# A change to a kernel

A Trainium2 kernel in raw Bass. Each change is traced through the code before it is run; then its result is given, and at the end why.

## The inputs

From the reference program:

~~~python
D_MODEL = 1024
BATCH = 1
SEQ = 256
DEPTH = 2
EPS = 1e-6
ROPE_THETA = 10000.0
MIX_WIDTH = 1024
RET_HEADS = 4
RET_HEAD_DIM = 128
RET_WIDTH = RET_HEADS * RET_HEAD_DIM
RET_CHUNK = 128
HGRN_HEADS = 4
HGRN_DK = 128
HGRN_DV = 128
HGRN_WIDTH = HGRN_HEADS * HGRN_DK
HGRN_CHUNK = 64
AB_IN = 4 * RET_WIDTH + 4 * HGRN_WIDTH
SB_HEADS = 4
SB_HEAD_DIM = 128
SB_WIDTH = SB_HEADS * SB_HEAD_DIM
DIFF_HEADS = 4
DIFF_QK_DIM = 64
DIFF_V_DIM = 128
DIFF_WIDTH = DIFF_HEADS * DIFF_V_DIM
CD_IN = 3 * SB_WIDTH + 3 * DIFF_WIDTH
Q_BLOCK = 128
N_GROUPS = 4
EXPERTS_PER_GROUP = 8
N_EXPERTS = N_GROUPS * EXPERTS_PER_GROUP
TOP_K = 2
EXPERT_FF = 512
ROW_BLOCK = 256
kernel_name = "hybrid_ret_hgrn2_stickbreak_diffattn_hiermoe"
F32 = jnp.float32
~~~

The reference program's inputs, by name, type and shape:

~~~text
x: float32 [1, 256, 1024]
positions: int32 [1, 256]
norm_mix: float32 [2, 1024]
norm_ffn: float32 [2, 1024]
w_in_ab: float32 [1, 1024, 4096]
w_out_ab: float32 [1, 1024, 1024]
ret_gnorm: float32 [1, 4, 128]
hgrn_lb_logits: float32 [3, 512]
hgrn_onorm: float32 [1, 4, 128]
w_in_cd: float32 [1, 1024, 3072]
w_out_cd: float32 [1, 1024, 1024]
diff_qnorm: float32 [1, 64]
diff_knorm: float32 [1, 64]
diff_lam_q1: float32 [1, 64]
diff_lam_k1: float32 [1, 64]
diff_lam_q2: float32 [1, 64]
diff_lam_k2: float32 [1, 64]
diff_subln: float32 [1, 128]
router_group_w: float32 [2, 1024, 4]
router_group_b: float32 [2, 4]
router_expert_w: float32 [2, 1024, 32]
router_expert_b: float32 [2, 32]
w_gate: float32 [2, 32, 1024, 512]
w_up: float32 [2, 32, 1024, 512]
w_down: float32 [2, 32, 512, 1024]
~~~

## The kernel

This version passes the check below. Parts that the changes do not touch are left out, as marked.

~~~python
from contextlib import ExitStack
import math
import numpy as np
import concourse.bass as bass
from concourse import mybir
ALU = mybir.AluOpType
ACT = mybir.ActivationFunctionType
F32 = mybir.dt.float32
I32 = mybir.dt.int32
AX = mybir.AxisListType.X
P = 128
SEQ = 256
D = 1024
LOG_EXP = "natural_log_exp_and_others"
TC = SEQ // P
KC = D // P
HEADS = 4
HD = 128
# ... lines 19 to 25 left out
N_EXPERTS = N_GROUPS * PER_GROUP
FF = 512
FC = FF // P
TILE = 4
SLOTS = P // TILE
QUADS = N_EXPERTS // TILE
OVER_ROUNDS = SEQ // SLOTS - 1
# ... lines 33 to 37 left out
UNIT = 4096
HALF = UNIT // 2
# ... lines 40 to 45 left out
PER_QUAD = MATRICES * TILE
QUARTERED = ((0, 0), (QUADS - 1, 2))
# ... lines 48 to 58 left out
TRI = 384
BLOCKS = ((5, 4, 0, 1, 2, 6, 3, 7), (3, 4, 0, 1, 5, 2))
OUT_ORDER = ((0, 1), (1, 0))
OUT_BANK = (4, 0)
X_BANK = (0, 4)
MIX_BANKS = ((0, 2), (6, 6))
TURNED = ((5, 4), (0, 1))
TURN_BANKS = (5, 5, 6, 7)
ROOTS = ((2, 2), (20, 8), (28, 8), (2, 2), (2, 2), (44, 16), (44, 16), (44, 8), (2, 2))
def shape_constants():
# ... lines 69 to 89 left out
    where, at = {}, 0
# ... lines 91 to 101 left out
def build(nc, t, where, const_width, stop_after=4):
    with ExitStack() as ctx:
# ... lines 104 to 116 left out
        psum = ctx.enter_context(nc.psum_tensor("psum", [P, 8, 512], F32))
        arena_w = (WIDE - 1) * UNIT
        taken = {}
        def part(who, width, shape=None, **dims):
# ... lines 121 to 137 left out
        ident, before, from_on = const("ident"), const("before"), const("from_on")
        ones = const("ones")
# ... lines 140 to 171 left out
        sel = sb("sel", [P, TC, P])[:, :, :]
# ... lines 173 to 175 left out
        y_sb = sb("y_sb", [P, D])[:, :]
# ... lines 177 to 183 left out
        xT = mixed[:, 0, :].rearrange("p (c s) -> p c s", c=KC)
        act_h = mixed[:, 1, 0:FF].rearrange("p (c s) -> p c s", c=FC)
        actT = mixed[:, 1, FF:2 * FF].rearrange("p (c s) -> p c s", c=FC)
        rw = sb("rw", [P, 2, KC, 36])
        rb = sb("rb", [P, 2, 36])
        gcol = sb("gcol", [P, 2, KC])
        lbt = sb("lbt", [P, 3, HEADS])
        lbw = sb("lbw", [P, 4, HEADS])
        dg = sb("dg", [P, 2, 64])
# ... lines 193 to 199 stand in the diff
                 "levels_ready", "scores_done", "st_ready", "pv_done", "sq_out", "out_used",
                 "roped", "turned", "turned_sb", "val_ready", "gate_sig", "gated", "mix_turned", "mixT_ready",
                 "out_first", "added", "finished",
                 "stick_abs", "stick_log", "stick_l", "stick_r", "stick_arg", "stick_a",
                 "diff_in", "diff_max", "diff_exp", "diff_a", "diff_turned", "diff_aT", "lam_dot", "lam_exp",
                 "logits_done", "group_max", "group_exp", "top_diff", "top_exp", "picked_ready", "ranks_done",
                 "route_ready", "norm_sq", "root_in", "root_out", "router_ready", "x_turned", "xT_first", "xT_second", "xT_third"]
        S = {n: sem(n) for n in names}
        proj_used = [sem(f"proj_used{i}") for i in range(2)]
# ... lines 209 to 215 stand in the diff
        n_moe = QUADS * PER_QUAD
        in_turn = []
        for l in range(2):
            in_turn += [(l, n, p) for n, p in enumerate(PLACES_IN[l] + PLACES_OUT)]
            in_turn += [(l, UNITS_IN[l] + UNITS_OUT + u, PLACES_MOE[u % len(PLACES_MOE)]) for u in range(n_moe)]
        def unit_base(layer):
            return layer * (UNITS_IN[0] + UNITS_OUT + n_moe)
        def moe_base(layer):
            return unit_base(layer) + UNITS_IN[layer] + UNITS_OUT
        def unit_place(layer, n):
            l, m, place = in_turn[unit_base(layer) + n]
            assert (l, m) == (layer, n)
            return place
        def expert_unit(layer, u):
            return UNITS_IN[layer] + UNITS_OUT + u
        def unit_free(layer, n):
            place = unit_place(layer, n)
            return max((i + 1 for i in range(unit_base(layer) + n) if in_turn[i][2] == place), default=0)
# ... lines 234 to 238 left out
        def slot(layer, n):
            place = unit_place(layer, n)
            return ring[:, place, :] if place < RING else wide[:, (place - RING) * UNIT:(place - RING + 1) * UNIT]
        def group_buffer(b):
            return ring[:, 2 * b:2 * b + 2, :].rearrange("p u (h n) -> p (u h) n", n=HALF)
        def wait_unit(eng, layer, n):
            eng.wait_ge(unit_landed[unit_place(layer, n)], unit_landings(layer, n))
        def and_wait(eng, instruction, signal, value):
            instruction.then_inc(signal, 1)
            eng.wait_ge(signal, value)
        def proj(g):
            return psum[:, 2 * (g % 2):2 * (g % 2) + 2, :]
        def wait_projected(eng, n):
            eng.wait_ge(S["unit_used"], n if n <= UNITS_IN[0] else unit_base(1) + n - UNITS_IN[0])
        def flat(a):
            return a.rearrange("p a b -> p (a b)")
# ... lines 255 to 257 left out
        def _(sp):
            w_in = (t["w_in_ab"], t["w_in_cd"])
            w_out = (t["w_out_ab"], t["w_out_cd"])
            def load_unit(layer, n, dst_cols, src):
                if unit_free(layer, n):
                    sp.wait_ge(S["unit_used"], unit_free(layer, n))
                sp.dma_start(dst_cols(slot(layer, n)), src).then_inc(unit_landed[unit_place(layer, n)], 16)
# ... lines 265 to 271 stand in the diff
                              src.rearrange("p e c n -> p e (c n)"))
                else:
                    src = t[w][layer, quad * TILE + j].rearrange("(p c) n -> p (c n)", c=rows)
                    load_unit(layer, expert_unit(layer, u), lambda s: s, src)
            def group_source(layer, quad, j):
                w, rows = (("w_gate", KC), ("w_up", KC), ("w_down", FC))[j // 2]
                part_ = slice((j % 2) * (rows // 2), (j % 2 + 1) * (rows // 2))
                src = t[w][layer, bass.ds(quad * TILE, TILE)].rearrange("e (p c) n -> p e c n", c=rows)[:, :, part_, :]
                return src.rearrange("p e c n -> p e (c n)")
            x_in = t["x"].rearrange("b (c p) d -> p (b c) d", p=P)
            sp.dma_start(x[:, 0, :], x_in[:, 0, :]).then_inc(S["x_first_landed"], 16)
            sp.dma_start(consts[:, 0:FIRST_CONSTS], t["consts"][:, 0:FIRST_CONSTS]).then_inc(S["first_landed"], 16)
            sp.dma_start(x[:, 1, :], x_in[:, 1, :]).then_inc(S["x_second_landed"], 16)
            def load_in(layer, n):
                b = BLOCKS[layer][n]
                src = w_in[layer][0].rearrange("(c p) n -> p c n", p=P)[:, :, b * 512:(b + 1) * 512]
                load_unit(layer, n, lambda s: s.rearrange("p (c n) -> p c n", c=KC), src)
            load_in(0, 0)
            with nc.allow_non_contiguous_dma("small tables"):
                sp.dma_start(pos_i[:, :], t["positions"].rearrange("b (c p) -> p (b c)", p=P)).then_inc(S["pos_landed"], 16)
                sp.dma_start(consts[:, FIRST_CONSTS:], t["consts"][:, FIRST_CONSTS:KEPT_CONSTS]).then_inc(S["consts_landed"], 16)
                sp.dma_start(lbt[:, :, :], t["hgrn_lb_logits"].rearrange("r (h p) -> p r h", p=P)).then_inc(S["lb_landed"], 16)
# ... lines 294 to 296 left out
                sp.dma_start(masks0, t["consts"][:, KEPT_CONSTS:LAYER1_CONSTS]).then_inc(S["masks0_landed"], 16)
# ... lines 298 to 314 left out
                for dst, src in small_loads:
                    sp.dma_start(dst, src).then_inc(S["small_landed"], 16)
            assert len(small_loads) == N_SMALL
            for layer in range(2):
                base = unit_base(layer)
# ... lines 320 to 326 stand in the diff
                    sp.wait_ge(S["unit_used"], last_use(0, RING + WIDE - 1))
                sp.dma_start(gain[:, :], t["norm_ffn"][layer:layer + 1, :].broadcast_to([P, D])).then_inc(S["gain_landed"], 16)
                for n in range(UNITS_OUT):
                    rows = slice(512 * OUT_ORDER[layer][n], 512 * (OUT_ORDER[layer][n] + 1))
                    src = w_out[layer][0, rows, :].rearrange("(c p) n -> p c n", p=P)
                    load_unit(layer, UNITS_IN[layer] + n, lambda s: s.rearrange("p (c n) -> p c n", c=4), src)
# ... lines 333 to 335 left out
                sp.wait_ge(S["gated"], 2 * (layer + 1))
                for u in range(4, 10):
                    load_expert_unit(layer, u)
                sp.wait_ge(S["logits_done"], layer + 1)
                sp.wait_ge(S["normed"], TC * (layer + 1))
                for u in range(10, n_moe):
                    load_expert_unit(layer, u)
                sp.wait_ge(S["route_ready"], layer + 1)
                count = sp.value_load(over_i[0:1, layer:layer + 1], min_val=0, max_val=SEQ)
                with sp.If(count > SLOTS):
                    sp.wait_ge(S["unit_used"], mb + n_moe)
                    m = M[layer]
                    def over_group(n, quad, j):
                        if not (isinstance(n, int) and n == 0 and j < OVER_BUFFERS):
                            sp.wait_ge(m["used"], n * GROUPS + (j + 1 - OVER_BUFFERS))
                        sp.dma_start(group_buffer(j % OVER_BUFFERS), group_source(layer, quad, j)).then_inc(
# ... lines 352 to 354 left out
                    with sp.Fori(1, QUADS) as i:
                        for j in range(GROUPS):
                            over_group(i, i, j)
                    with sp.Fori(1, OVER_ROUNDS) as r:
                        with sp.Fori(0, QUADS) as i:
                            for j in range(GROUPS):
                                over_group(r * QUADS + i, i, j)
                    sp.wait_ge(m["used"], OVER_ROUNDS * QUADS * GROUPS)
# ... lines 363 to 372 stand in the diff
                eng.wait_ge(S["unit_used"], i * PER_QUAD + (moe_base(layer) + matrices * TILE))
            else:
                eng.wait_ge(M[layer]["used"], (rnd - 1) * (QUADS * GROUPS) + i * GROUPS + 2 * matrices)
        def keep_busy(pe, times, bank, left, right):
            for _ in range(times):
                pe.matmul(psum[:, bank, 0:SEQ], left, right, start=True, stop=True, skip_group_check=True)
        def start_sums(pe, layer, banks):
            pe.wait_ge(M[layer]["y_ready"], 2)
# ... lines 381 to 388 stand in the diff
        def moe_pe(pe, layer, over, rnd):
# ... lines 390 to 402 stand in the diff
                        halfway()
                    b = (2 * matrix + j) % OVER_BUFFERS
                    pe.wait_ge(over_landed[layer, b], (((rnd - 1) * QUADS + i) * (GROUPS // OVER_BUFFERS)
                                                       + ((2 * matrix + j) // OVER_BUFFERS + 1)) * 16)
                    w = group_buffer(b).rearrange("p e (c n) -> p e c n", n=width)
                    for k in range(rows // 2):
                        c = j * (rows // 2) + k
                        for n in range(width // 512):
                            for e in range(TILE):
                                slots = slice(e * SLOTS, (e + 1) * SLOTS)
# ... lines 413 to 428 stand in the diff
                        for e in range(TILE):
                            if not quartered and c == 0 and n == 0:
                                wait_unit(pe, layer, units[e])
                            slots = slice(e * SLOTS, (e + 1) * SLOTS)
                            unit, at = (units[c // per], (e * per + c % per) * width) if quartered else (units[e], c * width)
                            mm = pe.matmul(psum[slots, out + n, :], inp[:, c, slots],
                                           slot(layer, unit)[:, at + 512 * n:at + 512 * (n + 1)],
                                           start=c == 0, stop=c == rows - 1)
                            if not quartered and c == rows - 1 and n == width // 512 - 1:
                                mm.then_inc(S["unit_used"], 1)
                    if quartered and (c + 1) % per == 0:
                        mm.then_inc(S["unit_used"], 1)
            pe.wait_ge(m["sel_ready"], n17 + 1)
            if over:
# ... lines 443 to 459 stand in the diff
                pe.wait_ge(m["act_ready"], n16 + i + 1)
                for c in range(FC):
                    pe.transpose(psum[:, GATE, c * P:(c + 1) * P], act_h[:, c, :], ident)
                for tc in range(TC):
                    mm = pe.transpose(psum[:, UP, tc * P:(tc + 1) * P], selw[:, tc, :], ident)
                mm.then_inc(m["turned"], 1)
                pe.wait_ge(m["actT_ready"], n16 + i + 1)
                pe.wait_ge(m["xT_ready"], (n17 + i) * 2 + 4)
                matrix(i, 2, YB, actT, FC, D)
            if over:
                with pe.Fori(0, QUADS) as i:
                    quad(i)
            else:
                for i in range(QUADS):
# ... lines 474 to 510 stand in the diff
        def moe_dve(dve, layer, over, rnd, after_one_hots=None):
            m = M[layer]
            n17, n16 = rnd * (QUADS + 1), rnd * QUADS
            STEPS = 1
            by_slot = lambda a: a.rearrange("p c (e s) -> p c e s", e=TILE)
            each_slot = const("iota").unsqueeze(1).unsqueeze(1).broadcast_to([P, TC, TILE, SLOTS])
            def of_quad(table, quad):
                return table[:, :, bass.ds(quad * TILE, TILE)].unsqueeze(3).broadcast_to([P, TC, TILE, SLOTS])
            def placed(dst, quad):
                steps["n"] += 1
                nc.vector.tensor_tensor(by_slot(dst), each_slot, of_quad(rank, quad), ALU.is_equal).then_inc(m["placed"], 1)
                dve.wait_ge(m["placed"], steps["base"] + steps["n"])
            def one_hots(quad):
                placed(sel, quad)
                nc.vector.tensor_tensor(sel, sel, small[:, 2:4].unsqueeze(2).broadcast_to([P, TC, P]),
                                        ALU.mult).then_inc(m["sel_ready"], 1)
            def weighted(quad):
                placed(selw, quad)
                return nc.vector.tensor_tensor(by_slot(selw), by_slot(selw), of_quad(wtab, quad), ALU.mult)
            steps = {"base": n17 * 2, "n": 0}
            if after_one_hots is None:
                dve.wait_ge(m["gathered"], n17 * 2)
            one_hots(0)
# ... lines 534 to 540 stand in the diff
                one_hots(i + 1)
                dve.wait_ge(m["sig_ready"], n16 + i + 1)
                turn(nc.vector.tensor_tensor(sig, psum[:, GATE, :], sig, ALU.mult))
                assert turn.n == STEPS
                wait_matrices(dve, layer, rnd, i, 2)
                nc.vector.tensor_tensor(act_h.rearrange("p c s -> p s c"), psum[:, UP, :].rearrange("p (s c) -> p s c", c=FC),
# ... lines 547 to 559 stand in the diff
            roots_asked.append((col, count))
            instruction.then_inc(S["root_in"], 1)
            dve.wait_ge(S["root_out"], len(roots_asked))
            v, y, z = small[:, col:col + count], small[:, 64:64 + count], small[:, 80:80 + count]
            turn(nc.vector.tensor_tensor(z, y, y, ALU.mult))
            turn(nc.vector.tensor_tensor(z, z, v, ALU.mult))
            turn(nc.vector.tensor_scalar(z, z, -0.5, 1.5, ALU.mult, ALU.add))
# ... lines 567 to 572 left out
            turn(nc.scalar.activation(y, small[:, col:col + count], ACT.Ln))
            nc.scalar.activation(y, y, ACT.Exp, scale=-0.5).then_inc(S["root_out"], 1)
        def square(act, n, tc):
            if n % 2 == 1:
                act.wait_ge(S["added"], (n - 1) + tc + 1)
# ... lines 578 to 597 stand in the diff
        def gained(dve, layer, tc, a, b):
# ... lines 599 to 611 stand in the diff
                dve.wait_ge(S["first_landed"], 16)
            dve.wait_ge(S["x_start_turned"], TC * layer + 1)
            gained(dve, layer, 0, 0, KC).then_inc(S["hT_first"], 1)
            dve.wait_ge(S["x_start_turned"], TC * layer + 2)
            gained(dve, layer, 1, KC // 2, KC).then_inc(S["hT_third"], 1)
            norm_root(dve, turn, 2 * layer)
            for tc in range(TC):
                r = nc.vector.tensor_scalar(diag[:, tc, :], ident, small[:, 2 + tc:3 + tc], None, ALU.mult)
# ... lines 620 to 627 left out
        def turn_x(pe, layer, tc):
            pe.wait_ge(S["added"], TC * layer + tc + 1)
            for c in range(KC):
                mm = pe.transpose(psum[:, X_BANK[layer] + 2 * tc + c // 4, (c % 4) * P:(c % 4 + 1) * P],
                                  x[:, tc, c * P:(c + 1) * P], ident)
            mm.then_inc(S["x_turned"], 1)
# ... lines 634 to 637 left out
        def turn_mixed(pe, layer, half):
            for tc in range(TC):
                for c in range(4):
                    from_c = 4 * OUT_ORDER[layer][half] + c
                    mm = pe.transpose(psum[:, MIX_BANKS[layer][half] + c // 2, (c % 2) * SEQ + tc * P:(c % 2) * SEQ + (tc + 1) * P],
                                      mixed[:, tc, from_c * P:(from_c + 1) * P], ident)
            mm.then_inc(S["mix_turned"], 1)
# ... lines 645 to 650 left out
        def _(pe):
            def project(layer, n, meanwhile=None):
                g = (0, UNITS_IN[0])[layer] + n
                wait_unit(pe, layer, n)
                if g >= 2:
                    pe.wait_ge(proj_used[g % 2], g // 2)
                w = slot(layer, n).rearrange("p (c n) -> p c n", c=KC)
                banks = proj(g)
                turned = BLOCKS[layer][n] in TURNED[layer]
                for m in range(HEADS if turned else TC):
                    for c in range(KC):
                        if turned:
                            mm = pe.matmul(banks[:, m // 2, (m % 2) * SEQ:(m % 2 + 1) * SEQ],
                                           w[:, c, m * P:(m + 1) * P], hT[:, c, :], start=c == 0, stop=c == KC - 1)
                        else:
                            mm = pe.matmul(banks[:, m, :], hT[:, c, m * P:(m + 1) * P], w[:, c, :],
                                           start=c == 0, stop=c == KC - 1)
                        for step in (meanwhile or {}).get(m * KC + c + 1, ()):
                            step()
                mm.then_inc(S["unit_used"], 1)
            def wait_hT(layer, first):
# ... lines 672 to 676 left out
            def inverse_row(layer):
                if layer == 0:
                    pe.wait_ge(S["consts_landed"], 16)
                pe.wait_ge(S["diag_ready"], layer + 1)
                pe.matmul(psum[:, 5, 0:SEQ], ones[:, 0:P], flat(diag), start=True, stop=True).then_inc(S["row_done"], 1)
# ... lines 682 to 684 left out
            def attend(bank, hd, s, v):
                cols = slice(hd * HD, (hd + 1) * HD)
                pe.matmul(psum[:, bank, cols], s[:, 0:P], v[:, 0, cols], start=True, stop=True)
                pe.matmul(psum[:, bank + 1, cols], s[:, P:SEQ], v[:, 0, cols], start=True, stop=False)
                mm = pe.matmul(psum[:, bank + 1, cols], s[:, SEQ:TRI], v[:, 1, cols], start=False, stop=True)
                mm.then_inc(S["pv_done"], 1)
            def turn_roped(col):
                for hd in range(HEADS):
                    for tc in range(TC):
                        mm = pe.transpose(psum[:, 6 + hd // 2, (hd % 2) * SEQ + tc * P:(hd % 2) * SEQ + (tc + 1) * P],
                                          mixed[:, tc, col + hd * HD:col + (hd + 1) * HD], ident)
                mm.then_inc(S["turned"], 1)
            def turn_half(layer, half):
                pe.wait_ge(S["gated"], 2 * layer + half + 1)
                if layer == 0:
                    pe.wait_ge(proj_used[half], 4)
# ... lines 701 to 705 left out
            def project_out(layer, meanwhile):
                for half in range(2):
                    pe.wait_ge(S["mixT_ready"], 2 * layer + half + 1)
                    wait_unit(pe, layer, UNITS_IN[layer] + half)
                    w = slot(layer, UNITS_IN[layer] + half).rearrange("p (c n) -> p c n", c=4)
                    for tc in range(TC):
                        for c in range(4):
                            for n in range(2):
                                mm = pe.matmul(psum[:, OUT_BANK[layer] + 2 * tc + n, :], mixT(half)[:, c, tc * P:(tc + 1) * P],
# ... lines 715 to 720 left out
                        if half == 1 and tc == 0:
                            mm.then_inc(S["out_first"], 1)
                    mm.then_inc(S["unit_used"], 1)
            def route_and_experts(layer):
                def logits(tc):
                    for c in range(KC):
                        mm = pe.matmul(psum[:, 4, tc * 36:(tc + 1) * 36], hT[:, c, tc * P:(tc + 1) * P],
# ... lines 728 to 742 left out
                mm = pe.matmul(psum[:, 5, 32:64], ones[:, 0:P], picked[:, 0, :], start=False, stop=True, skip_group_check=True)
                mm.then_inc(S["ranks_done"], 1)
                pe.matmul(psum[:, 4, 0:32], ones[:, 0:P], picked[:, 0, :], start=True, stop=False)
                mm = pe.matmul(psum[:, 4, 0:32], ones[:, 0:P], picked[:, 1, :], start=False, stop=True)
                mm.then_inc(S["ranks_done"], 1)
                moe_pe(pe, layer, 0, 0)
            pe.wait_ge(S["filler_ready"], 1)
            keep_busy(pe, 7, 0, spread[:, 0, :], flat(spread))
            pe.wait_ge(S["first_landed"], 16)
# ... lines 752 to 763 left out
            def scores_hgrn(hd):
                pe.wait_ge(S["near_ready"], 1)
                bank = next_scores()
                def at(t):
# ... lines 768 to 772 left out
                for width, x_level in reversed(list(zip(LEVELS, levels))):
                    for lo in range(0, SEQ, 2 * width):
                        mid = lo + width
                        cols = at(mid) if width < P else P
                        mm = pe.matmul(psum[lo % P:lo % P + width, bank, cols:cols + width], x_level[:, hd, lo:mid],
                                       x_level[:, hd, mid:mid + width], start=True, stop=True, skip_group_check=True)
                mm.then_inc(S["scores_done"], 1)
            def scores_ret(hd):
                bank = next_scores()
                causal(bank, qT[:, hd, :], kT[:, hd, :]).then_inc(S["scores_done"], 1)
# ... lines 783 to 805 left out
            project(0, 6)
            pe.wait_ge(S["val_ready"], 2)
            pe.wait_ge(S["st_ready"], 2 * HEADS)
            for hd in range(HEADS):
                attend(4, hd, st2[:, hd, :], val2)
            project(0, 7, {8: (lambda: turn_half(0, 0),)})
# ... lines 812 to 819 stand in the diff
                    pe.wait_ge(S["stick_abs"], hd)
                else:
                    pe.wait_ge(S["turned_sb"], 5)
                    pe.wait_ge(proj_used[0], 6)
                causal(4, qT[:, hd, :], kT[:, hd, :]).then_inc(S["scores_done"], 1)
            def stick_sums(hd):
# ... lines 826 to 832 left out
                mm = pe.matmul(psum[:, 5, SEQ:TRI], from_on, sbl[:, SEQ:TRI], start=True, stop=True, skip_group_check=True)
                mm.then_inc(S["stick_r"], 1)
            def diff_scores(hd):
# ... lines 836 to 839 left out
                for part_ in range(2):
                    rows = slice(64 * part_, 64 * part_ + 64)
                    pe.matmul(psum[:, 6 + part_, 0:P], q2T[rows, hd, 0:P], k2T[rows, hd, 0:P], start=True, stop=True)
                    mm = pe.matmul(psum[:, 6 + part_, P:TRI], q2T[rows, hd, P:SEQ], k2T[rows, hd, :], start=True, stop=True)
                mm.then_inc(S["scores_done"], 1)
            def diff_turn(hd):
# ... lines 846 to 853 left out
                pe.transpose(psum[:, TURN_BANKS[hd], SEQ:TRI], a[:, SEQ:TRI], ident).then_inc(S["diff_turned"], 1)
# ... lines 855 to 866 left out
                turn_roped(0)
            def turn_keys():
                pe.wait_ge(S["turned_sb"], 3)
                pe.wait_ge(S["roped"], 4)
# ... lines 871 to 877 stand in the diff
                           32: (then(diff_turn, 0),)})
            project(1, 4, {2: (then(diff_scores, 3), then(diff_turn, 1)), 4: (then(stick_scores, 0),),
                           8: (then(diff_turn, 2),),
                           12: (then(stick_sums, 0), then(stick_scores, 1), then(diff_turn, 3))})
            project(1, 5, {2: (then(stick_sums, 1), then(stick_scores, 2)), 4: (diff_attend,),
                           8: (then(stick_sums, 2), then(stick_scores, 3)), 12: (then(turn_half, 1, 0),)})
# ... lines 884 to 888 left out
        def _(act):
# ... lines 890 to 896 left out
            def keep_turned(dst, n):
                act.wait_ge(S["turned"], n)
                nc.scalar.copy(dst.rearrange("p (b a) t -> p b (a t)", b=2), psum[:, 6:8, :]).then_inc(S["turned_sb"], 1)
            def keep_first_half(layer):
                act.wait_ge(S["mix_turned"], 2 * layer + 1)
                keep_mixT(layer, 0, nc.scalar.copy).then_inc(S["mixT_ready"], 1)
            def finish_mixer(layer):
# ... lines 904 to 906 left out
                keep_xT(layer, 0, slice(0, 2), nc.scalar.copy).then_inc(S["xT_first"], 1)
                square(act, 2 * layer + 1, 1)
                act.wait_ge(S["x_turned"], TC * layer + 2)
                keep_xT(layer, 1, slice(0, 1), nc.scalar.copy).then_inc(S["xT_second"], 1)
# ... lines 911 to 922 left out
            def keep_values(dst, g, ready):
                wait_projected(act, g + 1)
                scaled(flat(dst), g, ACT.Copy).then_inc(S["val_ready"], 1)
                act.wait_ge(S["val_ready"], ready)
                nc.scalar.copy(small[0:1, 61:62], small[0:1, 60:61]).then_inc(proj_used[g % 2], 1)
            nc.scalar.preload_act_table_set(LOG_EXP)
            act.wait_ge(S["first_landed"], 16)
# ... lines 930 to 944 left out
            nc.scalar.activation(flat(near_q), tmp, ACT.Exp).then_inc(S["mid_exp"], 1)
            for i, x_level in enumerate(levels):
                act.wait_ge(S["level_in"], i + 1)
                nc.scalar.activation(flat(x_level), flat(x_level), ACT.Exp).then_inc(S["level_exp"], 1)
            act.wait_ge(S["q_scaled"], 1)
            nc.scalar.activation(flat(q2T), flat(qT), ACT.Sigmoid).then_inc(S["q_sig"], 1)
# ... lines 951 to 956 left out
            nc.scalar.activation(tmp, flat(psum[:, 6:8, :]), ACT.Square).then_inc(S["sq_out"], 1)
            take_root(act, turn)
            wait_projected(act, 7)
            scaled(flat(kT), 6, ACT.Sigmoid).then_inc(S["gate_sig"], 1)
            nc.scalar.preload_act_table_set(LOG_EXP)
            act.wait_ge(S["pv_done"], 2 * HEADS)
            nc.scalar.activation(tmp, flat(psum[:, 4:6, :]), ACT.Square).then_inc(S["sq_out"], 1)
# ... lines 964 to 966 left out
            scaled(flat(qT), 7, ACT.Sigmoid).then_inc(S["gate_sig"], 1)
# ... lines 968 to 975 left out
            def keep_keys():
                wait_projected(act, 12)
                nc.scalar.copy(flat(kT), flat(proj(11))).then_inc(S["turned_sb"], 1)
                act.wait_ge(S["turned_sb"], 5)
                nc.scalar.copy(small[0:1, 61:62], small[0:1, 60:61]).then_inc(proj_used[1], 1)
# ... lines 981 to 992 left out
            def diff_exp(hd):
                act.wait_ge(S["diff_max"], hd + 1)
                s = dss[:, hd % 2]
                at = 16 * (hd % 2)
# ... lines 997 to 1002 left out
            def diff_keep(hd):
                act.wait_ge(S["diff_turned"], hd + 1)
                nc.scalar.copy(diff_aT[:, hd, :], psum[:, TURN_BANKS[hd], 0:TRI]).then_inc(S["diff_aT"], 1)
# ... lines 1006 to 1027 left out
            nc.scalar.activation(tmp1, flat(psum[:, 0:2, :]), ACT.Square).then_inc(S["sq_out"], 1)
# ... lines 1029 to 1039 left out
        def _(pool):
            nc.gpsimd.memset(flat(spread), 0.0).then_inc(S["filler_ready"], 1)
            for layer in range(2):
                pool.wait_ge(S["gain_landed"], 16 * (layer + 1))
                for tc in range(TC):
                    pool.wait_ge(S["added"], 2 * layer + tc + 1)
                    nc.gpsimd.tensor_tensor(
                        h[:, tc].rearrange("p c q -> p q c"), x[:, tc, :].rearrange("p (q c) -> p q c", c=KC),
                        gain[:, :].rearrange("p (q c) -> p q c", c=KC), ALU.mult).then_inc(S["normed"], 1)
                pool.wait_ge(S["normed"], TC * (layer + 1))
                nc.gpsimd.memset(small[:, 62 + layer:63 + layer], 0.0).then_inc(S["gain_used"], 1)
        @block.vector
        def _(dve):
# ... lines 1053 to 1072 left out
            def rope_by_head(src, dst, width, cols, t1, t2):
                half = width // 2
# ... lines 1075 to 1089 left out
            def route(layer):
                def r3(at, n):
                    return rt[:, at:at + TC * n].rearrange("p (c n) -> p c n", c=TC)
                def over(a, n):
# ... lines 1094 to 1171 left out
                        V.tensor_scalar(rank[:, :, :], rank[:, :, :], -float(SLOTS), None, ALU.add).then_inc(m["round_done"], 1)
# ... lines 1173 to 1208 left out
            for hd in range(HEADS):
                cols = slice(hd * SEQ, (hd + 1) * SEQ)
# ... lines 1211 to 1254 left out
            def silu_gate(g, dst):
                dve.wait_ge(S["gate_sig"], g - 5)
                for tc in range(TC):
                    part_ = dst[:, tc * 512:(tc + 1) * 512]
# ... lines 1259 to 1342 left out
            def diff_in(hd):
# ... lines 1344 to 1348 left out
                at = 8 + 16 * (hd % 2)
                V.tensor_reduce(small[:, at:at + 2], s[:, :, 0:P], AX, ALU.min)
                V.tensor_reduce(small[:, at + 2:at + 4], s[:, :, P:TRI], AX, ALU.min).then_inc(S["diff_max"], 1)
            def diff_out(hd):
# ... lines 1353 to 1356 left out
                at = 12 + 16 * (hd % 2)
# ... lines 1358 to 1431 left out
~~~

## The check

Each version is built for the chip and then run in the instruction-level simulator with its race detector on. The run must end, and the outputs must be finite and agree with the reference within bounds. A version can fail by a data race, a semaphore race, a deadlock, NaN or inf, wrong values, a read of memory that it has not written, or a refusal by the build. The simulator fills memory that was never written with NaN and refuses most reads of bytes that still belong to an earlier tile.

## Change 1, to the kernel above

~~~diff
--- before.py
+++ after.py
@@ -193,7 +193,7 @@
         dlam = sb("dlam", [P, 4, 64])
         subln = sb("subln", [P, HD])
         over_i = sb("over_i", [P, 2], I32)
-        names = ["small_landed", "x_first_landed", "x_second_landed", "first_landed", "pos_landed", "lb_landed", "masks0_landed", "masks_landed", "consts_landed", "filler_ready", "gain_landed", "gain_used", "unit_used", "stored",
+        names = ["small_landed", "gather_begun", "xT_begun", "half_landed", "x_first_landed", "x_second_landed", "first_landed", "pos_landed", "lb_landed", "masks0_landed", "masks_landed", "consts_landed", "filler_ready", "gain_landed", "gain_used", "unit_used", "stored",
                  "act_turn", "dve_turn", "rope_args", "rope_ready", "pos_ready",
                  "squares", "normed", "x_start_turned", "hT_first", "hT_second", "hT_third", "diag_ready", "row_done", "f_scaled", "q_scaled", "lb_in", "lb_exp",
                  "f_sig", "f_ready", "f_log", "cum_ready", "q_sig", "mid_in", "mid_exp", "level_in", "level_exp", "near_ready",
@@ -209,7 +209,7 @@
         unit_landed = [sem(f"unit_landed{i}") for i in range(RING + WIDE)]
         over_landed = {(l, i): sem(f"over{l}_landed{i}") for l in range(2) for i in range(OVER_BUFFERS)}
         MOE_NAMES = ["sel_ready", "gathered", "xT_ready", "sig_ready", "act_ready",
-                     "turned", "actT_ready", "y_ready", "spread_first", "spread_second", "round_done",
+                     "turned", "actT_ready", "y_ready", "y_half", "spread_done", "round_done",
                      "turn", "used", "placed"]
         M = {l: {n: sem(f"moe{l}_{n}") for n in MOE_NAMES} for l in range(2)}
         block = ctx.enter_context(nc.Block())
@@ -265,7 +265,14 @@
             def load_expert_unit(layer, u):
                 quad, matrix, j = u // PER_QUAD, u // TILE % MATRICES, u % TILE
                 w, rows = (("w_gate", KC), ("w_up", KC), ("w_down", FC))[matrix]
-                if (quad, matrix) in QUARTERED:
+                if u == n_moe - 1:
+                    src = t["w_down"][layer, quad * TILE:(quad + 1) * TILE].rearrange("e (p c) n -> p e c n", c=rows)[:, :, rows - 1, :]
+                    n = expert_unit(layer, u)
+                    by_half = slot(layer, n).rearrange("p (b e n) -> p b e n", b=2, e=TILE)
+                    sp.wait_ge(S["unit_used"], unit_free(layer, n))
+                    for b, signal in enumerate((S["half_landed"], unit_landed[unit_place(layer, n)])):
+                        sp.dma_start(by_half[:, b], src[:, :, b * 512:(b + 1) * 512]).then_inc(signal, 16)
+                elif (quad, matrix) in QUARTERED:
                     part_ = slice(j * (rows // 4), (j + 1) * (rows // 4))
                     src = t[w][layer, quad * TILE:(quad + 1) * TILE].rearrange("e (p c) n -> p e c n", c=rows)[:, :, part_, :]
                     load_unit(layer, expert_unit(layer, u), lambda s: s.rearrange("p (e n) -> p e n", e=TILE),
@@ -320,7 +327,7 @@
                 for n in range(4 if layer == 0 else 0, UNITS_IN[layer]):
                     load_in(layer, n)
                 if layer == 1:
-                    sp.wait_ge(S["finished"], TC)
+                    sp.wait_ge(S["finished"], 2 * TC)
                     sp.dma_start(masks1, t["consts"][:, LAYER1_CONSTS:]).then_inc(S["masks_landed"], 16)
                 if layer == 1:
                     sp.wait_ge(S["gain_used"], 1)
@@ -363,10 +370,12 @@
                 with sp.Else():
                     sp.nop()
             out = t["out"].rearrange("b (c p) d -> p (b c) d", p=P)
-            for tc in range(TC):
-                sp.wait_ge(S["finished"], TC + tc + 1)
-                sp.dma_start(out[:, tc, :], x[:, tc, :]).then_inc(S["stored"], 16)
-            sp.wait_ge(S["stored"], 16 * TC)
+            for b in range(2):
+                for tc in range(TC):
+                    cols = slice(b * 512, (b + 1) * 512)
+                    sp.wait_ge(S["finished"], 4 + 2 * b + tc + 1)
+                    sp.dma_start(out[:, tc, cols], x[:, tc, cols]).then_inc(S["stored"], 16)
+            sp.wait_ge(S["stored"], 16 * 2 * TC)
         ACC, GATE, UP, YB = 0, 4, 5, 6
         def wait_matrices(eng, layer, rnd, i, matrices):
             if isinstance(rnd, int):
@@ -381,8 +390,8 @@
             for b in banks:
                 pe.matmul(psum[:, ACC + b, :], spread[:, 0, :], y_sb[:, 0:512], start=True, stop=False,
                           skip_group_check=True)
-        def spread_back(pe, tc):
-            for n in range(2):
+        def spread_back(pe, tc, halves=(0, 1)):
+            for n in halves:
                 mm = pe.matmul(psum[:, ACC + 2 * tc + n, :], spread[:, tc, :], y_sb[:, 512 * n:512 * (n + 1)],
                                start=False, stop=False, skip_group_check=True)
             return mm
@@ -390,13 +399,18 @@
             m = M[layer]
             n17, n16 = rnd * (QUADS + 1), rnd * QUADS
             mb = moe_base(layer)
+            def gather_chunks(a, b, bank=None):
+                for c in range(a, b):
+                    for tc in range(TC):
+                        mm = pe.matmul(psum[:, YB + c // 4 if bank is None else bank, (c % 4) * P:(c % 4 + 1) * P], h[:, tc, c, :],
+                                       sel[:, tc, :], start=tc == 0, stop=tc == TC - 1)
+                return mm
             def gather(chunks=KC // 2):
                 for half in range(2):
-                    for c in range(4 * half, 4 * half + chunks):
-                        for tc in range(TC):
-                            mm = pe.matmul(psum[:, YB + half, (c % 4) * P:(c % 4 + 1) * P], h[:, tc, c, :],
-                                           sel[:, tc, :], start=tc == 0, stop=tc == TC - 1)
-                    mm.then_inc(m["gathered"], 1)
+                    gather_chunks(4 * half, 4 * half + chunks).then_inc(m["gathered"], 1)
+            def gather_rest():
+                gather_chunks(4, 8).then_inc(m["gathered"], 1)
+                pe.wait_ge(m["xT_ready"], 1)
             def over_matrix(i, matrix, out, inp, rows, width, halfway):
                 for j in range(2):
                     if j == 1:
@@ -413,16 +427,18 @@
                                 mm = pe.matmul(psum[slots, out + n, :], inp[:, c, slots], w[:, e, k, 512 * n:512 * (n + 1)],
                                                start=c == 0, stop=c == rows - 1)
                     mm.then_inc(m["used"], 1)
-            def matrix(i, matrix, out, inp, rows, width, halfway=lambda: None, only_last=False):
+            def matrix(i, matrix, out, inp, rows, width, halfway=lambda: None, quarterway=lambda: None):
                 if over:
                     return over_matrix(i, matrix, out, inp, rows, width, halfway)
                 units = [expert_unit(layer, i * PER_QUAD + matrix * TILE + j) for j in range(TILE)]
                 quartered = (i, matrix) in QUARTERED
                 per = rows // 4
                 last = (i, matrix) == (QUADS - 1, 2)
-                for c in range(rows - per if last else 0, rows) if only_last else range(rows - per if last else rows):
+                for c in range(rows - per if last else rows):
                     if c == rows // 2:
                         halfway()
+                    if c == rows // 4:
+                        quarterway()
                     if quartered and c % per == 0:
                         wait_unit(pe, layer, units[c // per])
                     for n in range(width // 512):
@@ -443,17 +459,28 @@
                 pe.wait_ge(m["y_ready"], 2 * (n16 + 1))
             else:
                 pe.wait_ge(S["normed"], TC * (layer + 1))
-            gather()
             count = None
-            if not over:
+            if over:
+                gather()
+            else:
+                gather_chunks(0, 2, YB + 1).then_inc(S["gather_begun"], 1)
+                gather_chunks(2, 4).then_inc(m["gathered"], 1)
                 pe.wait_ge(S["route_ready"], layer + 1)
                 count = pe.value_load(over_i[0:1, layer:layer + 1], min_val=0, max_val=SEQ)
             def quad(i, last=False):
-                pe.wait_ge(m["xT_ready"], (n17 + i) * 2 + 1)
-                matrix(i, 0, GATE, xT, KC, FF, halfway=lambda: pe.wait_ge(m["xT_ready"], (n17 + i) * 2 + 2))
+                first = not over and i == 0
+                if first:
+                    pe.wait_ge(S["xT_begun"], layer + 1)
+                else:
+                    pe.wait_ge(m["xT_ready"], (n17 + i) * 2 + 1)
+                matrix(i, 0, GATE, xT, KC, FF, halfway=lambda: pe.wait_ge(m["xT_ready"], (n17 + i) * 2 + 2),
+                       quarterway=gather_rest if first else lambda: None)
                 pe.wait_ge(m["y_ready"], 2 * (n16 + i + 1))
                 for tc in range(TC):
                     spread_back(pe, tc)
+                if not last:
+                    up_and_down(i)
+            def up_and_down(i, last=False):
                 matrix(i, 1, UP, xT, KC, FF)
                 pe.wait_ge(m["sel_ready"], n17 + i + 2)
                 gather(1 if last else KC // 2)
@@ -474,37 +501,74 @@
                     quad(i, last=i == QUADS - 1)
             if over:
                 return
-            def last_quarter():
-                keep_busy(pe, 3, UP, ident, ones)
-                matrix(QUADS - 1, 2, YB, actT, FC, D, only_last=True)
+            def last_half(n):
+                if n == 0:
+                    pe.wait_ge(S["half_landed"], 16 * (layer + 1))
+                else:
+                    wait_unit(pe, layer, expert_unit(layer, n_moe - 1))
+                for e in range(TILE):
+                    slots = slice(e * SLOTS, (e + 1) * SLOTS)
+                    at = n * HALF + e * 512
+                    mm = pe.matmul(psum[slots, YB + n, :], actT[:, FC - 1, slots],
+                                   slot(layer, expert_unit(layer, n_moe - 1))[:, at:at + 512], start=False, stop=True)
+                return mm
+            def spread_half(n, tc):
+                spread_back(pe, tc, (n,)).then_inc(m["spread_done"], 1)
+            y_all = 2 * (QUADS + 1)
             with pe.If(count > SLOTS):
-                last_quarter()
+                up_and_down(QUADS - 1, last=True)
+                last_half(0).then_inc(m["y_half"], 1)
+                last_half(1).then_inc(S["unit_used"], 1)
                 with pe.Fori(0, OVER_ROUNDS) as r:
                     moe_pe(pe, layer, 1, r + 1)
-                pe.wait_ge(m["y_ready"], 2 * (QUADS * (OVER_ROUNDS + 1) + 1))
+                pe.wait_ge(m["y_ready"], 2 * QUADS * OVER_ROUNDS + y_all)
+                for n in range(2):
+                    for tc in range(TC):
+                        spread_half(n, tc)
             with pe.Else():
-                last_quarter()
-                pe.wait_ge(m["y_ready"], 2 * (QUADS + 1))
-            for tc, signal in enumerate(("spread_first", "spread_second")):
-                spread_back(pe, tc).then_inc(m[signal], 1)
+                up_and_down(QUADS - 1, last=True)
+                keep_busy(pe, 3, UP, ident, ones)
+                last_half(0).then_inc(m["y_half"], 1)
+                pe.wait_ge(m["y_ready"], y_all - 1)
+                for tc in range(TC):
+                    spread_half(0, tc)
+                last_half(1).then_inc(S["unit_used"], 1)
+                pe.wait_ge(m["y_ready"], y_all)
+                for tc in range(TC):
+                    spread_half(1, tc)
         def moe_act(act, layer, over, rnd):
             m = M[layer]
             n17, n16 = rnd * (QUADS + 1), rnd * QUADS
-            def keep_gathered(gathers):
-                for half in range(2):
+            def keep_gathered(gathers, first=False):
+                if first:
+                    act.wait_ge(S["gather_begun"], layer + 1)
+                    nc.scalar.copy(xT[:, 0:2, :], psum[:, YB + 1, 0:2 * P].rearrange("p (c s) -> p c s", s=P)).then_inc(S["xT_begun"], 1)
+                    act.wait_ge(m["gathered"], 1)
+                    nc.scalar.copy(xT[:, 2:4, :], psum[:, YB, 2 * P:4 * P].rearrange("p (c s) -> p c s", s=P)).then_inc(m["xT_ready"], 1)
+                for half in range(1 if first else 0, 2):
                     act.wait_ge(m["gathered"], gathers * 2 + (half - 1))
                     nc.scalar.copy(xT[:, 4 * half:4 * half + 4, :],
                                    psum[:, YB + half, :].rearrange("p (c s) -> p c s", s=P)).then_inc(m["xT_ready"], 1)
-            keep_gathered(n17 + 1)
-            with act.Fori(0, QUADS) as i:
+            def act_quad(i, last=False):
                 wait_matrices(act, layer, rnd, i, 1)
                 nc.scalar.activation(sig, psum[:, GATE, :], ACT.Sigmoid).then_inc(m["sig_ready"], 1)
                 keep_gathered(i + (n17 + 2))
                 act.wait_ge(m["turned"], n16 + i + 1)
                 nc.scalar.copy(actT, psum[:, GATE, :].rearrange("p (c s) -> p c s", c=FC))
                 nc.scalar.copy(spread, psum[:, UP, 0:TC * P].rearrange("p (c s) -> p c s", c=TC)).then_inc(m["actT_ready"], 1)
-                wait_matrices(act, layer, rnd, i, 3)
+                if last:
+                    act.wait_ge(m["y_half"], 1)
+                else:
+                    wait_matrices(act, layer, rnd, i, 3)
                 nc.scalar.copy(y_sb[:, 0:512], psum[:, YB, :]).then_inc(m["y_ready"], 1)
+                if last:
+                    wait_matrices(act, layer, rnd, i, 3)
+                    nc.scalar.copy(y_sb[:, 512:1024], psum[:, YB + 1, :]).then_inc(m["y_ready"], 1)
+            keep_gathered(n17 + 1, first=not over)
+            with act.Fori(0, QUADS if over else QUADS - 1) as i:
+                act_quad(i)
+            if not over:
+                act_quad(QUADS - 1, last=True)
         def clear_outputs(layer):
             nc.vector.memset(y_sb, 0.0).then_inc(M[layer]["y_ready"], 1)
             nc.vector.memset(flat(spread), 0.0).then_inc(M[layer]["y_ready"], 1)
@@ -534,7 +598,7 @@
             if after_one_hots is not None:
                 after_one_hots(layer)
             weighted(0)
-            with dve.Fori(0, QUADS) as i:
+            def dve_quad(i, last=False):
                 turn = InTurn(dve, m["turn"], (n16 + i) * STEPS)
                 steps.update(base=i * 2 + (n17 + 1) * 2, n=0)
                 dve.wait_ge(m["gathered"], i * 2 + (n17 + 1) * 2)
@@ -547,13 +611,19 @@
                                         sig.rearrange("p (s c) -> p s c", c=FC), ALU.mult).then_inc(m["act_ready"], 1)
                 dve.wait_ge(m["turned"], n16 + i + 1)
                 weighted(i + 1)
-                wait_matrices(dve, layer, rnd, i, 3)
-                nc.vector.tensor_copy(y_sb[:, 512:1024], psum[:, YB + 1, :]).then_inc(m["y_ready"], 1)
+                if not last:
+                    wait_matrices(dve, layer, rnd, i, 3)
+                    nc.vector.tensor_copy(y_sb[:, 512:1024], psum[:, YB + 1, :]).then_inc(m["y_ready"], 1)
+            with dve.Fori(0, QUADS if over else QUADS - 1) as i:
+                dve_quad(i)
+            if not over:
+                dve_quad(QUADS - 1, last=True)
         def add_experts(dve, layer):
-            for tc, signal in enumerate(("spread_first", "spread_second")):
-                dve.wait_ge(M[layer][signal], 1)
-                nc.vector.tensor_tensor(x[:, tc, :], x[:, tc, :], flat(psum[:, ACC + 2 * tc:ACC + 2 * tc + 2, :]),
-                                        ALU.add).then_inc(S["finished"], 1)
+            for n in range(2):
+                for tc in range(TC):
+                    part_ = x[:, tc, 512 * n:512 * (n + 1)]
+                    dve.wait_ge(M[layer]["spread_done"], 2 * n + tc + 1)
+                    nc.vector.tensor_tensor(part_, part_, psum[:, ACC + 2 * tc + n, :], ALU.add).then_inc(S["finished"], 1)
         roots_asked, roots_taken = [], []
         def inverse_root(dve, instruction, turn, col, count):
             assert ROOTS[len(roots_asked)] == (col, count)
@@ -578,20 +648,21 @@
             elif n == 0:
                 act.wait_ge(S[("x_first_landed", "x_second_landed")[tc]], 16)
             else:
-                act.wait_ge(S["finished"], tc + 1)
+                act.wait_ge(S["finished"], TC + tc + 1)
             nc.scalar.activation(mixed[:, tc, :], x[:, tc, :], ACT.Square,
                                  accum_out=small[:, tc:tc + 1]).then_inc(S["squares"], 1)
         def norm_root(dve, turn, n):
             dve.wait_ge(S["squares"], TC * (n + 1))
             inverse_root(dve, nc.vector.tensor_scalar(small[:, 2:4], small[:, 0:2], 1.0 / D, EPS, ALU.mult, ALU.add), turn, 2, 2)
         def turn_x_start(pe, layer, tc):
-            if layer == 0:
-                pe.wait_ge(S[("x_first_landed", "x_second_landed")[tc]], 16)
-            else:
-                pe.wait_ge(S["finished"], tc + 1)
-            for c in range(KC):
-                mm = pe.transpose(psum[:, 4 + 2 * tc + c // 4, (c % 4) * P:(c % 4 + 1) * P],
-                                  x[:, tc, c * P:(c + 1) * P], ident)
+            for half in range(2):
+                if layer == 0:
+                    pe.wait_ge(S[("x_first_landed", "x_second_landed")[tc]], 16)
+                else:
+                    pe.wait_ge(S["finished"], 2 * half + tc + 1)
+                for c in range(4 * half, 4 * half + 4):
+                    mm = pe.transpose(psum[:, 4 + 2 * tc + half, (c % 4) * P:(c % 4 + 1) * P],
+                                      x[:, tc, c * P:(c + 1) * P], ident)
             mm.then_inc(S["x_start_turned"], 1)
         def start_chunks(tc, a, b):
             return psum[:, 4 + 2 * tc:6 + 2 * tc, :].rearrange("p b (c t) -> p (b c) t", t=P)[:, a:b]
@@ -599,13 +670,15 @@
             return nc.vector.tensor_tensor(hT[:, a:b, tc * P:(tc + 1) * P], start_chunks(tc, a, b),
                                            gain_cols[:, layer, a:b].unsqueeze(2).broadcast_to([P, b - a, P]), ALU.mult)
         def begin_act(act, turn, layer):
-            for tc in range(TC):
+            for tc in range(TC if layer == 0 else 1):
                 square(act, 2 * layer, tc)
             act.wait_ge(S["x_start_turned"], TC * layer + 2)
             for c in range(KC // 2):
                 r = nc.scalar.activation(hT[:, c, P:SEQ], start_chunks(1, c, c + 1)[:, 0, :], ACT.Copy,
                                          scale=gain_cols[:, layer, c:c + 1])
             r.then_inc(S["hT_second"], 1)
+            if layer == 1:
+                square(act, 2, 1)
             take_root(act, turn)
         def begin_dve(dve, turn, layer):
             if layer == 0:
@@ -812,8 +885,7 @@
             pe.wait_ge(S["out_used"], 2)
             project_out(0, {(0, 0, 3): (lambda: turn_half(0, 1),)})
             route_and_experts(0)
-            for tc in range(TC):
-                turn_x_start(pe, 1, tc)
+            turn_x_start(pe, 1, 0)
             wait_hT(1, True)
             def stick_scores(hd):
                 if hd >= 1:
@@ -871,7 +943,7 @@
                 turn_roped(GROUP_W)
             def then(f, *args):
                 return lambda: f(*args)
-            project(1, 0, {8: (then(wait_hT, 1, False),), 12: (then(inverse_row, 1),)})
+            project(1, 0, {2: (then(turn_x_start, pe, 1, 1),), 8: (then(wait_hT, 1, False),), 12: (then(inverse_row, 1),)})
             project(1, 1, {16: (turn_queries,)})
             project(1, 2, {32: (turn_keys,)})
             project(1, 3, {8: (then(diff_scores, 0),), 16: (then(diff_scores, 1),), 24: (then(diff_scores, 2),),
~~~

### Trace

1. Hunks, in order.
- Names: adds `gather_begun`, `xT_begun`, `half_landed`. Per layer, `spread_first/second` become `y_half`, `spread_done`.
- `load_expert_unit`: the last unit is loaded as two column halves.
- masks1 waits for `finished` 4. Output leaves in four DMAs.
- PE: `spread_back` takes halves, `gather_chunks` and `gather_rest` split the first gather over banks 6 and 7, and `matrix` gains `quarterway`.
- PE: the last quad's up and down matrices move into If/Else, with `last_half` and `spread_half`.
- ACT: split first copy. The last quad is peeled and ACT makes both y copies.
- DVE: last quad peeled, no y copy there. `add_experts` works on four half rows.
- Layer start: `turn_x_start` in halves, the tc=1 part inside `project(1, 0)`. The second square comes later on ACT.

2. Semaphore budget: three new global names. The per-layer list stays at 14, since two names replace two. The printed names make about 90 global, plus 28 per-layer and the ring ones, under the 256 on the core, of which some are reserved.

3. Last unit load. Source after `[:, :, rows - 1, :]` is [128, 4, 1024] and each half is [128, 4, 512]. The slot viewed `p (b e n)` is 2·4·512 = 4096, so the shapes match. `last_half` reads `n * HALF + e * 512` with HALF 2048, the same layout. Chunk 3 of w_down goes with `actT[:, FC - 1]`. `half_landed` gets 16 per layer and is awaited at 16, then 32. The slot's own semaphore still gets exactly 16, so later `unit_landings` hold. Two DMAs in flight never share a semaphore here. Both halves sit behind the `unit_free` wait.

4. `unit_used` for the last matrix: `range(rows - per)` gives c = 0, 1, 2 and three increments; `last_half(1)` gives the fourth, in both branches. The total reaches mb + n_moe, which SP's overflow path and ACT's `wait_matrices(..., 3)` (7·12 + mb + 12) need.

5. First gather. PE writes chunks 0, 1 to bank 7 columns 0:256 (`gather_begun`), then chunks 2, 3 to bank 6 columns 256:512 (`gathered` 1). ACT copies bank 7 into xT 0:2 (`xT_begun`), then bank 6 `2 * P:4 * P` into xT 2:4 (`xT_ready` 1). Does `gather_rest` overwrite bank 7 under ACT's read? PE has passed `pe.wait_ge(S["xT_begun"], layer + 1)` first, so no. While ACT reads bank 6, PE writes banks 7 and 4.

6. Order in `matrix(0, 0)`: c = 0, 1 use xT 0:2. At c = 2 `gather_rest` runs, raises `gathered` to 2 and waits `xT_ready` 1. At c = 4 `halfway` waits for 2. ACT's half-1 wait is 1·2 + 0 = 2, met by that gather. No cycle: ACT's copy to `xT_ready` 1 needs only `gathered` 1. The GATE group stays open in bank 4, while the gathers' start flags clear only banks 6 and 7.

7. Is sel replaced too soon, now that half of the gather is late? `dve_quad(0)` waits for `gathered` 2 before `one_hots(1)`, and that is after the last read of sel. Bank 4, holding the earlier router sums, is still entered only behind `route_ready` as before.

8. The peeled quad 7. `one_hots(8)` now takes static columns 32:36 of rank, and `weighted(8)` the same of wtab. The table widths are left out. The passing loop reached the same addresses at i = 7, so the touched bytes do not change. ACT waits for `gathered` 17 and 18, and PE's `gather(1)` supplies both.

9. Counting `y_ready`: 2 from the clear, 14 from quads 0 to 6, which is 16. `quad(7)` on PE waits for 16 before the up matrix. So 17 (`y_all - 1`) can only be ACT's first-half copy, and 18 the second. In the overflow case `2 * QUADS * OVER_ROUNDS + y_all` equals 2·(1 + 8·(rounds + 1)); the first round's gather waits for 18. The counts agree.

10. y_sb hazards. ACT writes 0:512 after `y_half`, later in PE's program than `spread_back` of quad 7, and MATMULs complete in program order. It writes 512:1024 after the final `unit_used`. DVE's older write there is ordered through `y_ready` 16 and PE. Read of a half-finished bank 6? `y_half` is attached to the final matmul of bank 6 with c = 3. PE writes bank 7 meanwhile in the If branch, a different bank.

11. `keep_busy` writes bank 5 inside Else. ACT's copy from UP to spread is covered by `actT_ready`, and DVE's read of UP by `act_ready`, both awaited earlier in `up_and_down`. The added sums touch ACC banks while bank 7 holds open groups, so no written bits are lost.

12. Removed DVE wait: `wait_matrices(..., 3)` on the last quad. What leaned on it? In an overflow round DVE waits for `gathered` 18 before sel, then its `placed` increment and wait stand between the old selw multiply and the new selw write. DVE's rank update follows a `placed` wait covering its last read. Without overflow, `add_experts` waits for `spread_done`. By 4 every read of y_sb and spread is finished, so a later clear is ordered.

13. `add_experts`: signals 1 to 4 go with banks 0, 2, 1, 3, the same order as `spread_half` (0,0), (0,1), (1,0), (1,1). While DVE reads bank 0, PE may write 2 or 7, never 0. `finished` is 1..4 in layer 0 and 5..8 in layer 1; the stores wait for 4 + 2b + tc + 1, and `stored` sums to 64.

14. Layer 1 start. `turn_x_start(pe, 1, 0)` waits for `finished` 1 (columns 0:512) and 3 (the rest of row block 0). It writes banks 4, 5. Then `project(1, 0)` uses g = 8, banks 0 and 1, whose DVE reads were 1 and 3: closed by the wait for 3. After step 2, the tc=1 transposes wait for 2 and 4 and write banks 6, 7, already copied out. Banks 2, 3 are next used by `project(1, 1)`, after `finished` 4.

15. Could PE stop on data that needs tc=1? Block 3 is not turned in layer 1, so m = 0 reads only `hT[:, c, 0:128]`, written under `hT_first`. m = 1 begins at step 9, behind `wait_hT(1, False)` at step 8. The body of `wait_hT` is left out; `hT_first` itself needs only `x_start_turned` 3. DVE and ACT then wait for 4, which step 2 supplies without needing them.

16. ACT: `square` tc=0 waits for `finished` 3 and overwrites mixed row 0 (xT), all of whose PE reads are over. tc=1 waits for 4, then overwrites act_h and actT, already read by `last_half(1)`. `squares` reaches 6 before the root, and `diag_ready` is wanted only at step 12. No cycle appears. masks1 waits for 4, so for all adds.

17. Weighing. No printed line gives an unordered access, an ambiguous count or a stall. The riskiest new access is `gather_rest` writing bank 7, closed by the `xT_begun` wait; next is the transposing inside `project(1, 0)`, closed by the waits for `finished` 2 and 4, with the reads of its result closed by the step-8 wait. The remaining doubt lies in hidden bodies. Forecast: the version should pass.

Verdict before the run: it passes the check (chance of passing: 86 in 100).

### Result

The version passed the check. It also gave the right result on a Trainium2 chip.

## Why change 1 passed

A near version failed with a data race:

~~~text
PsumBankConflict: PSUM bank conflict (core 0): Activation READ(psum) and the earlier PE WRITE(psum) both use PSUM bank 6, partitions 0-31, and nothing orders them: the earlier instruction is PE instruction #405 and engine Activation is only synchronized with PE instructions through #401.
Prior Instruction I-1228 :  PE Matmult out=[dt.float32@psum_set+3456:[[4096, 128], [1, 128]]] in=[dt.float32@sel_set+128:[[256, 128], [1, 128]], dt.float32@h_set+1408:[[2048, 128], [1, 128]]] start_tensor_calc=False stop_tensor_calc=True tile_size=(128, 128) tile_position=(0, 0)  update:S[moe0_gathered]++1
[cut]
~~~

From that version to this one:

~~~diff
--- before.py
+++ after.py
@@ -400,8 +400,8 @@
             n17, n16 = rnd * (QUADS + 1), rnd * QUADS
             mb = moe_base(layer)
-            def gather_chunks(a, b):
+            def gather_chunks(a, b, bank=None):
                 for c in range(a, b):
                     for tc in range(TC):
-                        mm = pe.matmul(psum[:, YB + c // 4, (c % 4) * P:(c % 4 + 1) * P], h[:, tc, c, :],
+                        mm = pe.matmul(psum[:, YB + c // 4 if bank is None else bank, (c % 4) * P:(c % 4 + 1) * P], h[:, tc, c, :],
                                        sel[:, tc, :], start=tc == 0, stop=tc == TC - 1)
                 return mm
@@ -464,5 +464,5 @@
                 gather()
             else:
-                gather_chunks(0, 2).then_inc(S["gather_begun"], 1)
+                gather_chunks(0, 2, YB + 1).then_inc(S["gather_begun"], 1)
                 gather_chunks(2, 4).then_inc(m["gathered"], 1)
                 pe.wait_ge(S["route_ready"], layer + 1)
@@ -543,5 +543,5 @@
                 if first:
                     act.wait_ge(S["gather_begun"], layer + 1)
-                    nc.scalar.copy(xT[:, 0:2, :], psum[:, YB, 0:2 * P].rearrange("p (c s) -> p c s", s=P)).then_inc(S["xT_begun"], 1)
+                    nc.scalar.copy(xT[:, 0:2, :], psum[:, YB + 1, 0:2 * P].rearrange("p (c s) -> p c s", s=P)).then_inc(S["xT_begun"], 1)
                     act.wait_ge(m["gathered"], 1)
                     nc.scalar.copy(xT[:, 2:4, :], psum[:, YB, 2 * P:4 * P].rearrange("p (c s) -> p c s", s=P)).then_inc(m["xT_ready"], 1)
~~~

The place most easily broken is the split first gather. PE raises `gather_begun` and goes straight on to `gather_chunks(2, 4)` without waiting for ACT, so ACT's first copy may run beside those four matmuls. `gather_chunks(0, 2, YB + 1)` puts chunks 0 and 1 in bank 7 and ACT reads them there, while chunks 2 and 3 go to bank 6. Bank 6 is read only after `act.wait_ge(m["gathered"], 1)`. Bank 7 is not rewritten by `gather_rest` before `pe.wait_ge(S["xT_begun"], layer + 1)`.

The near version kept all four chunks in bank 6. Its message names PE #405, output `psum_set+3456`: 6·512 + 384, which is chunk 3 in bank 6, updating `moe0_gathered`. ACT was synchronized only through #401, four instructions earlier, which fits the last matmul before `gather_begun`. The ACT read is likely the copy of `psum[:, YB, 0:2 * P]`; its columns are disjoint from chunk 3's.

The deciding rule is in the message and in the Trainium skill's PSUM page: two engines must not access one bank in the same quadrant unordered, whatever the columns. That page gives a PE write against a ScalarE read there as a hardware collision error, so the near fault would matter on a chip (not run).

The trace in hindsight. Step 5 decided it: it places the two chunk pairs in banks 7 and 6 and finds the `xT_begun` wait. It asks only about `gather_rest`; it never names the pair of ACT's bank 7 read beside PE's chunk 2 and 3 writes, though its bank numbers close it.

Step 13 is false in "PE may write 2 or 7": `spread_half(1, tc)` needs only `y_ready` 18, so banks 1 and 3 are possible too. All are different from bank 0.

Steps 8 and 15 touch left-out lines: the table widths and the body of `wait_hT`. The pass settles these for the check, and the chip run gave the right result.

To carry over. When a PSUM handover is split so that another engine starts reading early, check that the writes still to come go to a different bank (or at least a different quadrant) than the part being read or are ordered after that read, since disjoint columns of one bank in the same quadrant do not suffice.
